# Reordering work across queues and engines: start-up loads, the SGU gate's value normalisation, and query/key statistics in the MLA head groups

A Trainium2 kernel in raw Bass, reviewed for correctness before it was run.

## The reference

~~~python
import math
import jax
import jax.numpy as jnp
from jax import lax
import numpy as np
D_MODEL = 1024
BATCH = 1
SEQ = 512
DEPTH = 2
DEC_BATCH = 1
DEC_SEQ = 64
PAST_LEN = 1024
CHUNK = 64
N_MIXERS = 2
N_A = (DEPTH + 1) // 2
N_B = DEPTH // 2
SGU_CHUNK = 128
D_SGU = 2 * D_MODEL
SGU_GROUP_DIM = 128
SGU_GROUPS = D_SGU // SGU_GROUP_DIM
N_HEADS = 16
Q_LORA = 384
KV_LORA = 256
NOPE_DIM = 64
ROPE_DIM = 32
V_DIM = 64
QK_DIM = NOPE_DIM + ROPE_DIM
ATTN_SCALE = 1.0 / math.sqrt(QK_DIM)
ROPE_BASE = 10000.0
Q_BLOCK = 128
D_FF = 4 * D_MODEL
EPS = 1e-6
NEG_INF = -1e30
kernel_name = 'streaming_sgu_mla_hybrid_step'
def rms_norm(x, g):
    xf = x.astype(jnp.float32)
    y = xf * lax.rsqrt(jnp.mean(xf * xf, axis=-1, keepdims=True) + EPS)
    return (y * g.astype(jnp.float32)).astype(x.dtype)
def rope(x, pos):
    half = ROPE_DIM // 2
    inv = ROPE_BASE ** (-jnp.arange(half, dtype=jnp.float32) / half)
    ang = pos.astype(jnp.float32)[:, None] * inv[None, :]
    ang = ang.reshape((ang.shape[0],) + (1,) * (x.ndim - 3) + (half,))
    cos, sin = jnp.cos(ang), jnp.sin(ang)
    xf = x.astype(jnp.float32)
    x1, x2 = xf[..., :half], xf[..., half:]
    return jnp.concatenate([x1 * cos - x2 * sin, x1 * sin + x2 * cos], axis=-1).astype(x.dtype)
def chunk_causal_mask(n):
    c = jnp.arange(n) // CHUNK
    return c[:, None] >= c[None, :]
def sgu_mixer(h, w_in, norm_g, w_s, b_s, w_out, rows):
    B, S, _ = h.shape
    z = jax.nn.gelu(h @ w_in, approximate=False)
    u, v = jnp.split(z, 2, axis=-1)
    v = rms_norm(v, norm_g)
    ws = w_s[:, :rows, :rows] * chunk_causal_mask(rows).astype(w_s.dtype)[None]
    vg = v.reshape(B, S // rows, rows, SGU_GROUPS, SGU_GROUP_DIM)
    mixed = jnp.einsum('gij,bcjgd->bcigd', ws, vg) + b_s[:, :rows].T[None, None, :, :, None]
    y = u * mixed.reshape(B, S, D_SGU)
    return y @ w_out, v
def mla_project(h, pos, w_in, q_norm_g, kv_norm_g, w_uq, q_nope_g, q_rope_g, k_rope_g):
    B, S, _ = h.shape
    a = h @ w_in
    c_q, c_kv, k_r = jnp.split(a, [Q_LORA, Q_LORA + KV_LORA], axis=-1)
    c_q = rms_norm(c_q, q_norm_g)
    c_kv = rms_norm(c_kv, kv_norm_g)
    k_r = rope(rms_norm(k_r, k_rope_g), pos)
    q = (c_q @ w_uq).reshape(B, S, N_HEADS, QK_DIM)
    q_nope = rms_norm(q[..., :NOPE_DIM], q_nope_g)
    q_rope = rope(rms_norm(q[..., NOPE_DIM:], q_rope_g), pos)
    return q_nope, q_rope, c_kv, k_r
def mla_expand(c_kv, w_ukv, k_nope_g):
    B, S, _ = c_kv.shape
    kv = (c_kv @ w_ukv).reshape(B, S, N_HEADS, NOPE_DIM + V_DIM)
    k_nope = rms_norm(kv[..., :NOPE_DIM], k_nope_g)
    return k_nope, kv[..., NOPE_DIM:]
def mla_attend(q_nope, q_rope, k_nope, k_rope, v, mask):
    s = (jnp.einsum('bqhd,bkhd->bhqk', q_nope, k_nope, preferred_element_type=jnp.float32)
         + jnp.einsum('bqhr,bkr->bhqk', q_rope, k_rope, preferred_element_type=jnp.float32)) * ATTN_SCALE
    if mask is not None:
        s = jnp.where(mask, s, NEG_INF)
    p = jax.nn.softmax(s, axis=-1).astype(v.dtype)
    return jnp.einsum('bhqk,bkhd->bqhd', p, v)
def mla_prompt_attention(q_nope, q_rope, k_nope, k_rope, v):
    B, S = q_nope.shape[:2]
    nq = S // Q_BLOCK
    qn_b = q_nope.reshape(B, nq, Q_BLOCK, N_HEADS, NOPE_DIM).transpose(1, 0, 2, 3, 4)
    qr_b = q_rope.reshape(B, nq, Q_BLOCK, N_HEADS, ROPE_DIM).transpose(1, 0, 2, 3, 4)
    k_chunk = jnp.arange(S) // CHUNK
    def one_block(args):
        bi, qn, qr = args
        q_chunk = (bi * Q_BLOCK + jnp.arange(Q_BLOCK)) // CHUNK
        mask = k_chunk[None, :] <= q_chunk[:, None]
        return mla_attend(qn, qr, k_nope, k_rope, v, mask[None, None])
    o = lax.map(one_block, (jnp.arange(nq), qn_b, qr_b))
    return o.transpose(1, 0, 2, 3, 4).reshape(B, S, N_HEADS * V_DIM)
def sqrelu_mlp(h, w_up, w_down):
    return jnp.square(jax.nn.relu(h @ w_up)) @ w_down
def setup_inputs(seed: int = 0) -> dict:
    key = jax.random.key(seed)
    ks = jax.random.split(key, 24)
    def nrm(k, shape, scale):
        return jax.random.normal(k, shape, jnp.float32) * scale
    def gain(k, shape):
        return 1.0 + 0.1 * jax.random.normal(k, shape, jnp.float32)
    return {
        'x_prompt': nrm(ks[0], (BATCH, SEQ, D_MODEL), 1.0),
        'x_sample': nrm(ks[1], (DEC_BATCH, DEC_SEQ, D_MODEL), 1.0),
        'cache_kv_latent': nrm(ks[2], (N_B, DEC_BATCH, PAST_LEN, KV_LORA), 1.0),
        'cache_k_rope': nrm(ks[3], (N_B, DEC_BATCH, PAST_LEN, ROPE_DIM), 1.0),
        'mix_norm_g': gain(ks[4], (DEPTH, D_MODEL)),
        'mlp_norm_g': gain(ks[5], (DEPTH, D_MODEL)),
        'sgu_w_in': nrm(ks[6], (N_A, D_MODEL, 2 * D_SGU), D_MODEL ** -0.5),
        'sgu_norm_g': gain(ks[7], (N_A, D_SGU)),
        'sgu_w_s': nrm(ks[8], (N_A, SGU_GROUPS, SGU_CHUNK, SGU_CHUNK), 0.5 * SGU_CHUNK ** -0.5),
        'sgu_b_s': gain(ks[9], (N_A, SGU_GROUPS, SGU_CHUNK)),
        'sgu_w_out': nrm(ks[10], (N_A, D_SGU, D_MODEL), D_SGU ** -0.5),
        'mla_w_in': nrm(ks[11], (N_B, D_MODEL, Q_LORA + KV_LORA + ROPE_DIM), D_MODEL ** -0.5),
        'mla_q_norm_g': gain(ks[12], (N_B, Q_LORA)),
        'mla_kv_norm_g': gain(ks[13], (N_B, KV_LORA)),
        'mla_w_uq': nrm(ks[14], (N_B, Q_LORA, N_HEADS * QK_DIM), Q_LORA ** -0.5),
        'mla_w_ukv': nrm(ks[15], (N_B, KV_LORA, N_HEADS * (NOPE_DIM + V_DIM)), KV_LORA ** -0.5),
        'mla_q_nope_g': gain(ks[16], (N_B, NOPE_DIM)),
        'mla_q_rope_g': gain(ks[17], (N_B, ROPE_DIM)),
        'mla_k_nope_g': gain(ks[18], (N_B, NOPE_DIM)),
        'mla_k_rope_g': gain(ks[19], (N_B, ROPE_DIM)),
        'mla_w_o': nrm(ks[20], (N_B, N_HEADS * V_DIM, D_MODEL), (N_HEADS * V_DIM) ** -0.5),
        'mlp_w_up': nrm(ks[21], (DEPTH, D_MODEL, D_FF), D_MODEL ** -0.5),
        'mlp_w_down': nrm(ks[22], (DEPTH, D_FF, D_MODEL), D_FF ** -0.5),
    }
def reference(x_prompt, x_sample, cache_kv_latent, cache_k_rope, mix_norm_g, mlp_norm_g,
              sgu_w_in, sgu_norm_g, sgu_w_s, sgu_b_s, sgu_w_out,
              mla_w_in, mla_q_norm_g, mla_kv_norm_g, mla_w_uq, mla_w_ukv,
              mla_q_nope_g, mla_q_rope_g, mla_k_nope_g, mla_k_rope_g, mla_w_o,
              mlp_w_up, mlp_w_down):
    n_prompt = x_prompt.shape[1]
    n_new = x_sample.shape[1]
    pos_prompt = jnp.arange(n_prompt)
    pos_sample = PAST_LEN + jnp.arange(n_new)
    xp, xs = x_prompt, x_sample
    lat_p, kr_p, lat_s, kr_s, sgu_v_s = [], [], [], [], []
    for i in range(DEPTH):
        j = i // N_MIXERS
        hp = rms_norm(xp, mix_norm_g[i])
        hs = rms_norm(xs, mix_norm_g[i])
        if i % N_MIXERS == 0:
            sgu_w = (sgu_w_in[j], sgu_norm_g[j], sgu_w_s[j], sgu_b_s[j], sgu_w_out[j])
            mp, _ = sgu_mixer(hp, *sgu_w, SGU_CHUNK)
            ms, v_new = sgu_mixer(hs, *sgu_w, n_new)
            sgu_v_s.append(v_new)
        else:
            proj = (mla_w_in[j], mla_q_norm_g[j], mla_kv_norm_g[j], mla_w_uq[j],
                    mla_q_nope_g[j], mla_q_rope_g[j], mla_k_rope_g[j])
            qn, qr, c, kr = mla_project(hp, pos_prompt, *proj)
            kn, v = mla_expand(c, mla_w_ukv[j], mla_k_nope_g[j])
            mp = mla_prompt_attention(qn, qr, kn, kr, v) @ mla_w_o[j]
            lat_p.append(c)
            kr_p.append(kr)
            qn, qr, c, kr = mla_project(hs, pos_sample, *proj)
            c_all = jnp.concatenate([cache_kv_latent[j], c], axis=1)
            kr_all = jnp.concatenate([cache_k_rope[j], kr], axis=1)
            kn, v = mla_expand(c_all, mla_w_ukv[j], mla_k_nope_g[j])
            o = mla_attend(qn, qr, kn, kr_all, v, None)
            ms = o.reshape(o.shape[0], n_new, N_HEADS * V_DIM) @ mla_w_o[j]
            lat_s.append(c)
            kr_s.append(kr)
        xp = xp + mp
        xs = xs + ms
        xp = xp + sqrelu_mlp(rms_norm(xp, mlp_norm_g[i]), mlp_w_up[i], mlp_w_down[i])
        xs = xs + sqrelu_mlp(rms_norm(xs, mlp_norm_g[i]), mlp_w_up[i], mlp_w_down[i])
    new_kv_latent_prompt = jnp.stack(lat_p)
    new_k_rope_prompt = jnp.stack(kr_p)
    new_kv_latent_sample = jnp.stack(lat_s)
    new_k_rope_sample = jnp.stack(kr_s)
    new_sgu_v_sample = jnp.stack(sgu_v_s)
    return (xp, xs, new_kv_latent_prompt, new_k_rope_prompt, new_kv_latent_sample, new_k_rope_sample, new_sgu_v_sample)
_drawn_inputs = setup_inputs
def setup_inputs(seed=0):
    import zlib
    import numpy as np
    out = dict(_drawn_inputs(seed))
    spreads = {}
    factors = {'cache_k_rope': 3.539,
     'mla_q_norm_g': 8.0,
     'mla_q_nope_g': 8.0,
     'mla_q_rope_g': 8.0,
     'mla_k_nope_g': 8.0}
    for name, (base, spread) in spreads.items():
        noise = np.random.default_rng([zlib.crc32(name.encode()), seed]).standard_normal(out[name].shape)
        drawn = base * np.exp(spread * noise) if base else spread * noise
        out[name] = jnp.asarray(drawn.astype(out[name].dtype))
    for name, factor in factors.items():
        out[name] = (out[name] * factor).astype(out[name].dtype)
    return out
~~~

## The kernel before

This version passed the check below.

Parts that the change does not touch are left out, as marked.

~~~python
from contextlib import ExitStack
import numpy as np
import concourse.bass as bass
from concourse import mybir
F32 = mybir.dt.float32
F32R = mybir.dt.float32r
ALU = mybir.AluOpType
ACT = mybir.ActivationFunctionType
AX_X = mybir.AxisListType.X
P = 128
D = 1024
KD = D // P
SEQ, DEC, PAST = 512, 64, 1024
T = SEQ + DEC
TH = T // 2
NT = 5
ROWS = [P] * 4 + [DEC]
CHUNK = 64
DS = 2 * D
GROUPS = DS // P
DFF = 4 * D
HEADS, NOPE, ROPE, VD = 16, 64, 32, 64
QK = NOPE + ROPE
QL, KL = 384, 256
KEYS = SEQ + PAST + DEC
KT_N = 13
SKEYS = PAST + DEC
EPS = 1e-6
MASKED = -1e30
SCALE = 1.0 / float(QK) ** 0.5
HG = 4
NG = HEADS // HG
UNIT = 1024
SLOTS = 4
SCRATCH = 26112
U_V = 0
U_SGU = 16
U_MLP0 = 48
U_IN = 112
U_GRP = 120
U_O = 136
U_MLP1 = 144
UNITS = 208
F_SGU, F_MLP0, F_O, F_MLP1 = 0, 32, 96, 104
B_SGU, B_MLP0, B_O, B_MLP1 = 0, 16, 48, 56
PROMPT = [("prompt", h, b) for h in range(HG) for b in range(4)]
ITEMS = PROMPT[:3] + [("sample", 0, 0), ("sample", 1, 0)] + PROMPT[3:]
NI = len(ITEMS)
SAMPLE_ITEM = 3
PIECES = []
# ... lines 51 to 55 left out
NP = len(PIECES)
EVEN_PIECES = (NP + 1) // 2
RING = 3
SCORE_BANK, PIECE_BANK, OUT_BANK = 0, 3, 6
OUTS = [("prompt", 0), ("sample", 0), ("prompt", 1), ("prompt", 2), ("sample", 1), ("prompt", 3)]
NO = len(OUTS)
# ... lines 62 to 84 left out
ORDER = attention_order()
ACT_ORDER = []
# ... lines 87 to 107 left out
SCORE_PLAN = score_banks()
def build_trunk(nc, xt, gains, stream, ws, bs, sgu_gcol, sgu_grow, cache_ct, cache_krt, lat_g, q_nope_g,
                q_rope_g, k_nope_g, rope_cs, mask_rows, out_x, out_kv, out_kr, out_v):
    with ExitStack() as ctx:
        sem_of = lambda name: ctx.enter_context(nc.semaphore(name))
# ... lines 113 to 133 left out
        LAT = QL + KL + ROPE
# ... lines 135 to 203 left out
        ps = ctx.enter_context(nc.psum_tensor("ps", [P, 8, 512], F32))
# ... lines 205 to 289 left out
        TILE_BANKS = (2, 0)
        STAT = 7
        SETUPS = 6
        CONSTS = 6
        def halves(a):
            return a.rearrange("p (n c) -> p n c", n=2)
        def tile_psum(slot):
            b = TILE_BANKS[slot]
            return ps[:, b:b + 2, 0:TH]
# ... lines 299 to 328 left out
            item, tiles = PIECES[p]
            w = len(tiles) * P
            eng.wait_ge(piece_turned, g * NP + (p + 1))
            if p >= RING:
                eng.wait_ge(pv_done, g * NP + (p - RING + 1))
            copy(turned[:, p % RING, 0:w], ps[:, PIECE_BANK + p % RING, 0:w]).then_inc(piece_set, 1)
        def piece_set(p):
            return piece_odd if p % 2 else piece_even
        def pieces_by(p):
            return NP - EVEN_PIECES if p % 2 else EVEN_PIECES
        block = ctx.enter_context(nc.Block())
        @block.sync
        def _(sp):
            for u in range(SLOTS):
                sp.dma_start(raw[:, u, :], stream[u]).then_inc(raw_loaded[u], 16)
            with sp.Fori(1, UNITS // SLOTS, 1) as i:
                for u in range(SLOTS):
                    sp.wait_ge(split_lo, (i - 1) * SLOTS + u + 1)
                    sp.dma_start(raw[:, u, :], stream[i * SLOTS + u]).then_inc(raw_loaded[u], 16)
        @block.gpsimd
        def _(pool):
            loads, units = pool.alloc_register("loads"), pool.alloc_register("units")
            nc.gpsimd.memset(ident[:], 0.0).then_inc(ident_zero, 1)
            nc.gpsimd.memset(ones[:], 1.0).then_inc(ones_set, 1)
            nc.gpsimd.memset(var_tok[:], 1.0).then_inc(set_up, 1)
            nc.gpsimd.memset(ss_v[:], 1.0).then_inc(set_up, 1)
            nc.gpsimd.memset(ss_lat[:], 1.0).then_inc(set_up, 1)
            nc.gpsimd.memset(ss_q[:], 1.0).then_inc(set_up, 1)
            nc.gpsimd.memset(ss_k[:], 1.0).then_inc(set_up, 1)
            pool.wait_ge(ident_zero, 1)
            nc.gpsimd.affine_select(out=ident[:], in_=ident[:], compare_op=ALU.not_equal, fill=1.0, base=0,
                                    pattern=[[-1, P]], channel_multiplier=1).then_inc(ident_set, 1)
            def split(u, n, i, first=False):
# ... lines 362 to 366 left out
                pool.wait_ge(raw_loaded[u], 16 if first else loads)
                nc.gpsimd.tensor_scalar(w_hi[:, u, :], raw[:, u, :], 1.0, 0.0, ALU.mult, ALU.add).then_inc(split_hi, 1)
                pool.wait_ge(split_hi, n + 1)
                nc.gpsimd.tensor_tensor(w_lo[:, u, :], raw[:, u, :], w_hi[:, u, :].bitcast(F32),
# ... lines 371 to 388 left out
            with pool.Fori(0, NG, 1) as g:
# ... lines 390 to 400 left out
                for tiles, rows in ((slice(0, 4), P), (slice(4, 5), DEC)):
                    nc.gpsimd.tensor_tensor(q_tok[0:rows, tiles, :, NOPE:QK], rope_a[0:rows, tiles],
                                            rope_b[0:rows, tiles], ALU.add).then_inc(q_ready, 1)
                for u in range(SLOTS):
                    split(u, g * SLOTS + (U_GRP + SLOTS + u), g + (U_GRP + SLOTS) // SLOTS)
# ... lines 406 to 409 left out
        def _(pe):
# ... lines 411 to 431 left out
            H = (h_hi, h_lo)
            HID = (hid_hi, hid_lo)
# ... lines 434 to 476 left out
            with pe.Fori(0, 2, 1) as half:
# ... lines 478 to 480 left out
                with pe.Fori(0, 2, 1) as i:
                    for u in range(4):
# ... lines 483 to 486 left out
                        pe.wait_ge(tok_read, 10 + 20)
                        pe.wait_ge(vn_ready, g * 2 + 2)
                        pe.wait_ge(mix_read, g * 2 + 2)
                        b = 4 + 2 * (u % 2)
# ... lines 491 to 553 left out
            def head_group(g, first):
# ... lines 555 to 586 left out
                for j in range(KT_N):
                    r = key_rows(j)
                    keys = slice(key_at(j), key_at(j) + r)
                    if j >= 4:
                        pe.wait_ge(k_ready, g * KT_N + (j - 3))
                    elif j == 3:
                        pe.wait_ge(q_read, g * NT + NT)
                    elif j and not first:
                        pe.wait_ge(hid_ready, g * 2 + B_O)
                    for k in range(2):
                        w = slice(k * 512, (k + 1) * 512)
                        last = three(ps[0:r, key_bank(j), :], cT_hi[:, k, keys], cT_lo[:, k, keys],
                                     w_hi[:, 3, w], w_lo[:, 3, w], k == 0, k == 1)
                    last.then_inc(kv_done if j < KT_N - 1 else unit_done, 1)
                    if j >= 3:
                        turn_keys(j - 3)
# ... lines 603 to 626 left out
                def score(i):
                    _, a, blk = ITEMS[i]
                    (bank,), (before,) = SCORE_PLAN[("score", i)]
                    if before is None:
                        pe.wait_ge(qT_set, g * NT + NT)
                        if bank == SCORE_BANK + 2:
                            pe.wait_ge(k_ready, g * KT_N + (KT_N - 1))
                    elif before[0] == "gather":
                        pe.wait_ge(hid_ready, g * 2 + (B_O + 1))
# ... lines 636 to 643 left out
                def score_samples():
                    pe.wait_ge(kT_set, g * KT_N + KT_N)
                    for pair in range(2):
                        def part(pair, hh, kt, width):
# ... lines 648 to 710 left out
                if first:
                    pe.wait_ge(rows_loaded, 48)
                pe.wait_ge(kT_set, g * KT_N + 4)
                for step, n in ORDER:
                    if step == "score":
# ... lines 716 to 736 left out
        def _(dve):
            def norm_stats(s):
                dve.wait_ge(stat_summed, s + 1)
                nc.vector.tensor_scalar(var_tok[:, 0:4], ps[:, STAT, 0:4], 1.0 / D, EPS, ALU.mult,
                                        ALU.add).then_inc(var_set, 1)
                nc.vector.tensor_scalar(var_tok[0:DEC, 4:5], ps[0:DEC, STAT, 4:5], 1.0 / D, EPS, ALU.mult,
                                        ALU.add).then_inc(var_set, 1)
                dve.wait_ge(var_set, 2 * s + 2)
                nc.vector.reciprocal(inv_tok[:], var_tok[:]).then_inc(inv_set, 1)
            def norm_diagonal(s):
                dve.wait_ge(rms_set, s + 1)
# ... lines 748 to 752 left out
            def clear_sums():
                nc.vector.memset(sq_sum[:], 0.0).then_inc(sq_added, 1)
            def next_operand(m, slot, s):
                dve.wait_ge(h_hi_set, m + (8 * s + 1))
                xm, hm, lm = x[:, ds(m, 1), :], h_hi[:, ds(m, 1), :], h_lo[:, ds(m, 1), :]
                nc.vector.scalar_tensor_tensor(out=lm, in0=xm, scalar=gains_sb[:, s, ds(m, 1)],
                                               in1=hm.bitcast(F32), op0=ALU.mult,
                                               op1=ALU.subtract).then_inc(h_ready, 1)
                dve.wait_ge(x_sq, m + (8 * s + 1))
                dve.wait_ge(sq_added, m + (9 * s + 1))
                nc.vector.tensor_tensor(sq_sum[:], sq_sum[:], act_t[:, slot, :], ALU.add).then_inc(sq_added, 1)
            def add_to_x(u, m, f, n):
                dve.wait_ge(unit_done, n + 1)
                dve.wait_ge(tile_read, f + 2)
                xm = x[:, ds(m, 1), :].rearrange("p o (n c) -> p (o n) c", n=2)
                nc.vector.tensor_tensor(xm, tile_psum(u % 2), xm, ALU.add).then_inc(tile_read, 1)
            nc.vector.memset(ws_sb[CHUNK:P, :, 0:CHUNK], 0.0).then_inc(set_up, 1)
            dve.wait_ge(gains_loaded, 16)
            clear_sums()
            for k in range(KD):
                next_operand(k, k % 2, 0)
            dve.wait_ge(set_up, SETUPS)
            dve.wait_ge(ident_set, 1)
            norm_stats(0)
            norm_diagonal(0)
            dve.wait_ge(const_loaded, 16 * CONSTS)
            dve.wait_ge(ss_v_set, 4 * NT)
            nc.vector.reduce_sum(ss_v1[:], ss_v[:], AX_X).then_inc(rms_v_step, 1)
            dve.wait_ge(rms_v_step, 1)
            nc.vector.tensor_scalar(ss_v1[:], ss_v1[:], 1.0 / DS, EPS, ALU.mult, ALU.add).then_inc(rms_v_step, 1)
            dve.wait_ge(rms_v_step, 2)
            nc.vector.reciprocal(ss_v1[:], ss_v1[:]).then_inc(rms_v_step, 1)
            dve.wait_ge(rms_v_set, 1)
            dve.wait_ge(rms_bc_set, 2)
            def gate(half):
                dve.wait_ge(half_loaded, half * 48 + 48)
                with dve.Fori(0, 2, 1) as i:
                    for u in range(4):
                        slot = u % 2
                        m = i * 4 + u
                        g = i * 4 + (half * 8 + u)
                        f = i * 4 + (half * 16 + u)
                        for tiles, r in ((slice(0, 4), P), (slice(4, 5), DEC)):
                            n = tiles.stop - tiles.start
                            nc.vector.tensor_tensor(vn[0:r, slot, tiles, :], v[0:r, tiles, ds(g * P, P)],
                                                    rms_v[0:r, tiles].unsqueeze(2).broadcast_to([r, n, P]),
                                                    ALU.mult).then_inc(vn_ready, 1)
                        dve.wait_ge(unit_done, f + (U_SGU + 1))
                        nc.vector.tensor_tensor(halves(act_t[:, slot, :]), tile_psum(slot), halves(rms_bc[:]),
                                                ALU.mult).then_inc(tile_read, 1)
                        dve.wait_ge(mix_done, g + 1)
                        b = 4 + 2 * slot
                        bias = b_bc[:, ds(m, 1), :]
                        nc.vector.scalar_tensor_tensor(
                            out=mixed[:, 0:SEQ].rearrange("p (c i) -> p c i", c=4),
                            in0=ps[:, b, :].rearrange("p (c i) -> p c i", c=4), scalar=sgu_g[:, ds(g, 1)],
                            in1=bias.broadcast_to([P, 4, P]), op0=ALU.mult, op1=ALU.add).then_inc(mix_read, 1)
                        nc.vector.scalar_tensor_tensor(
                            out=mixed[:, SEQ:T].unsqueeze(1), in0=ps[:, b + 1:b + 2, 0:DEC],
                            scalar=sgu_g[:, ds(g, 1)], in1=bias[:, :, 0:DEC], op0=ALU.mult,
                            op1=ALU.add).then_inc(mix_read, 1)
                        dve.wait_ge(u_set, g + 1)
                        dve.wait_ge(mix_read, g * 2 + 6)
                        nc.vector.tensor_tensor(mixed[:], mixed[:], act_t[:, slot, :], ALU.mult).then_inc(y_set, 1)
                        dve.wait_ge(hid_hi_set, g + 1)
                        nc.vector.tensor_tensor(hid_lo[:, ds(m, 1), :], mixed[:].unsqueeze(1),
                                                hid_hi[:, ds(m, 1), :].bitcast(F32),
                                                ALU.subtract).then_inc(hid_ready, 1)
            def project_back(f0, n0, last_s=None):
# ... lines 822 to 829 left out
            gate(0)
            nc.vector.scalar_tensor_tensor(out=v_out[:], in0=v[0:DEC, 4, :], scalar=rms_v[0:DEC, 4:5],
                                           in1=v_out[:], op0=ALU.mult, op1=ALU.mult).then_inc(v_out_set, 1)
            project_back(8, U_SGU + 8)
            gate(1)
# ... lines 835 to 858 left out
            half = ROPE // 2
            nc.vector.memset(krr[:, :, 0:NOPE], 0.0).then_inc(krr_step, 1)
            nc.vector.scalar_tensor_tensor(out=gq_col[0:NOPE, :], in0=gq_col[0:NOPE, :], scalar=SCALE,
                                           in1=gk_col[0:NOPE, :], op0=ALU.mult, op1=ALU.mult).then_inc(gq_step, 1)
            nc.vector.memset(gq_col[NOPE:QK, :], SCALE).then_inc(gq_step, 1)
            nc.vector.tensor_tensor(cs_q[:, 0], cs_sb[:, 0], gq_row[:].unsqueeze(1).broadcast_to([P, NT, ROPE]),
                                    ALU.mult).then_inc(gq_step, 1)
# ... lines 866 to 875 left out
            def norm_latents(which, steps, roots, sums_wanted):
                parts = [(0, QL), (QL, KL), (QL + KL, ROPE)]
                dve.wait_ge(ss_lat_set, sums_wanted)
                for w in which:
                    nc.vector.tensor_scalar(ss_lat[:, w, :], ss_lat[:, w, :], 1.0 / parts[w][1], EPS, ALU.mult,
                                            ALU.add).then_inc(lat_step, 1)
                dve.wait_ge(lat_step, steps + len(which))
                lo, hi = which[0], which[-1] + 1
                nc.vector.reciprocal(ss_lat[:, lo:hi, :], ss_lat[:, lo:hi, :]).then_inc(lat_step, 1)
                dve.wait_ge(rms_lat_set, roots)
                for w in which:
# ... lines 887 to 903 left out
            def rotate_rope_key():
                dve.wait_ge(lat_ready, 3 * NT)
                for tiles, r in ((slice(0, 4), P), (slice(4, 5), DEC)):
                    k_in = lat[0:r, tiles, QL + KL:QL + KL + ROPE]
                    a, b = rope_a[0:r, tiles, 0, :], rope_b[0:r, tiles, 0, :]
                    nc.vector.tensor_tensor(a, k_in, cs_sb[0:r, 0, tiles, :], ALU.mult).then_inc(krr_step, 1)
                    nc.vector.tensor_tensor(b[:, :, 0:half], k_in[:, :, half:ROPE], cs_sb[0:r, 1, tiles, 0:half],
                                            ALU.mult).then_inc(krr_step, 1)
                    nc.vector.tensor_tensor(b[:, :, half:ROPE], k_in[:, :, 0:half], cs_sb[0:r, 1, tiles, half:ROPE],
                                            ALU.mult).then_inc(krr_step, 1)
                dve.wait_ge(krr_step, 7)
                for tiles, r in ((slice(0, 4), P), (slice(4, 5), DEC)):
                    nc.vector.tensor_tensor(krr[0:r, tiles, NOPE:QK], rope_a[0:r, tiles, 0, :],
                                            rope_b[0:r, tiles, 0, :], ALU.add).then_inc(krr_step, 1)
            norm_latents((0,), 0, 1, NT)
            split_latents(range(0, NT))
            norm_latents((1, 2), 2, 2, 3 * NT)
            def gather(pair, g):
                kt = g * 2 + pair
                prompt, sample = gather_psum(pair)
                dve.wait_ge(hid_hi_set, kt + (B_O + 1))
                nc.vector.tensor_tensor(hid_lo[:, ds(kt, 1), 0:SEQ], prompt,
                                        hid_hi[:, ds(kt, 1), 0:SEQ].bitcast(F32), ALU.subtract)
                nc.vector.tensor_tensor(hid_lo[:, ds(kt, 1), SEQ:T], sample,
                                        hid_hi[:, ds(kt, 1), SEQ:T].bitcast(F32), ALU.subtract).then_inc(hid_ready, 1)
            dve.wait_ge(gq_step, 5)
            def head_group(g, first):
                if first:
                    split_latents(range(NT, 2 * NT))
                    rotate_rope_key()
                else:
                    gather(1, g - 1)
                for t in range(NT):
                    r = ROWS[t]
                    dve.wait_ge(q_sq_set, g * NT + (t + 1))
                    nc.vector.reduce_sum(ss_q[0:r, t].rearrange("p h s -> p (h s)"),
                                         q_sq[0:r, t % 2, :].rearrange("p (s c) -> p s c", c=ROPE),
                                         AX_X).then_inc(q_step_d, 1)
                dve.wait_ge(q_step_d, g * 9 + 5)
                nc.vector.tensor_tensor(ss_q2[:], ss_q[:, :, :, 0], ss_q[:, :, :, 1], ALU.add).then_inc(q_step_d, 1)
                dve.wait_ge(q_step_d, g * 9 + 6)
                nc.vector.tensor_scalar(ss_q[:, :, :, 0:2], ss_q2[:].unsqueeze(3).broadcast_to([P, NT, HG, 2]),
                                        1.0 / NOPE, EPS, ALU.mult, ALU.add).then_inc(q_step_d, 1)
                nc.vector.tensor_scalar(ss_q[:, :, :, 2], ss_q[:, :, :, 2], 1.0 / ROPE, EPS, ALU.mult,
                                        ALU.add).then_inc(q_step_d, 1)
                dve.wait_ge(q_step_d, g * 9 + 8)
                nc.vector.reciprocal(ss_q[:], ss_q[:]).then_inc(q_step_d, 1)
                def norm_keys(j):
                    r = key_rows(j)
                    dve.wait_ge(rms_k_set, g * KT_N + (j + 1))
                    if j >= 3:
                        dve.wait_ge(k_turned, g * KT_N + (j - 2))
                    nc.vector.tensor_tensor(
                        k_norm[0:r, j % 3], ps[0:r, key_bank(j), 0:HG * NOPE].rearrange("p (h c) -> p h c", h=HG),
                        rms_k[0:r, j % 2].unsqueeze(2).broadcast_to([r, HG, NOPE]), ALU.mult).then_inc(k_ready, 1)
                def take_queries(t):
                    r = ROWS[t]
                    dve.wait_ge(q_turned, g * NT + (t + 1))
                    nc.vector.tensor_scalar(
                        qT[0:QK, :, cols(t)], ps[0:QK, t % 2, :].rearrange("p (h c) -> p h c", h=HG)[:, :, 0:r],
                        gq_col[0:QK, 0:1], None, ALU.mult).then_inc(qT_set, 1)
                for j in range(KT_N):
                    r = key_rows(j)
                    base = g * (3 * KT_N) + 3 * j
                    dve.wait_ge(k_sq_set, g * KT_N + (j + 1))
                    nc.vector.reduce_sum(ss_k[0:r, j % 2], k_sq[0:r, j % 2].rearrange("p (h c) -> p h c", h=HG),
                                         AX_X).then_inc(k_step, 1)
                    if j >= 1:
                        norm_keys(j - 1)
                    dve.wait_ge(k_step, base + 1)
                    nc.vector.tensor_scalar(ss_k[:, j % 2], ss_k[:, j % 2], 1.0 / NOPE, EPS, ALU.mult,
                                            ALU.add).then_inc(k_step, 1)
                    dve.wait_ge(k_step, base + 2)
                    nc.vector.reciprocal(ss_k[:, j % 2], ss_k[:, j % 2]).then_inc(k_step, 1)
                    if 7 <= j < 7 + NT:
                        take_queries(j - 7)
                norm_keys(KT_N - 1)
                def row_max(i, scores):
                    dve.wait_ge(scored, g * NI + (i + 1))
                    at = stat_of(i)
                    nc.vector.reduce_max(neg_max[:, at:at + 1], scores, AX_X, negate=True).then_inc(max_set, 1)
                for step, n in ORDER:
                    if step == "score":
                        w = (ITEMS[n][2] + 1) * P
                        row_max(n, ps[:, SCORE_PLAN[(step, n)][0][0], 0:w])
                    elif step == "samples":
                        row_max(SAMPLE_ITEM, sample_scores(0))
                        dve.wait_ge(probs_set, g * NI + (SAMPLE_ITEM + 1))
                        row_max(SAMPLE_ITEM + 1, sample_scores(1))
                    elif step == "turn" and n % 2:
                        take_piece(dve, nc.vector.tensor_copy, n, g, piece_odd)
                    elif step == "pv":
                        item, tiles = PIECES[n]
                        kind, a, blk = ITEMS[item]
# ... lines 998 to 1002 left out
                        dve.wait_ge(probs_set, g * NI + (item + 1))
                        nc.vector.reciprocal(inv_sums[:, i0:end], sums[:, i0:end]).then_inc(inv_sums_set, 1)
                        dve.wait_ge(inv_sums_set, g * NO + (o + 1))
                        dve.wait_ge(pv_done, g * NP + (n + 1))
                        if kind == "prompt":
                            at = (a % 2) * VD
                            nc.vector.tensor_tensor(
                                o_tok[:, a // 2, 0:4, at:at + VD],
                                ps[:, out_bank(o), 0:4 * VD].rearrange("p (b c) -> p b c", b=4),
                                inv_sums[:, i0:end].unsqueeze(2).broadcast_to([P, 4, VD]),
                                ALU.mult).then_inc(o_read, 1)
                        else:
                            nc.vector.tensor_scalar(o_tok[0:DEC, a, 4, 0:VD], ps[0:DEC, out_bank(o), 0:VD],
                                                    inv_sums[0:DEC, i0:end], None, ALU.mult)
                            nc.vector.tensor_scalar(o_tok[0:DEC, a, 4, VD:2 * VD], ps[DEC:2 * DEC, out_bank(o), 0:VD],
                                                    inv_sums[DEC:2 * DEC, i0:end], None,
                                                    ALU.mult).then_inc(o_read, 1)
                    elif step == "gather":
                        gather(n, g)
            head_group(0, True)
            with dve.Fori(1, NG, 1) as g:
                head_group(g, False)
            gather(1, NG - 1)
            project_back(F_O, U_O, last_s=3)
            mlp(F_MLP1, U_MLP1, B_MLP1, 3, 2, None)
        @block.scalar
        def _(act):
            act.dma_start(gains_sb[:], gains).then_inc(gains_loaded, 16)
            for k in range(KD):
                act.dma_start(x[:, k, :], xt[:, k, :]).then_inc(x_loaded[k], 16)
            for dst, src in ((sgu_g[:], sgu_gcol),
                             (v_out[:], sgu_grow.partition_broadcast(DEC)),
                             (gq_row[:], q_rope_g.partition_broadcast(P)),
                             (gq_col[0:NOPE, :], q_nope_g), (gk_col[0:NOPE, :], k_nope_g),
                             (cs_sb[:], rope_cs)):
                act.dma_start(dst, src).then_inc(const_loaded, 16)
            def load_half(half):
                at = slice(8 * half, 8 * half + 8)
                act.dma_start(ws_sb[0:CHUNK, :, :], ws[0:CHUNK, at, :]).then_inc(half_loaded, 16)
                act.dma_start(ws_sb[CHUNK:P, :, CHUNK:P], ws[CHUNK:P, at, CHUNK:P]).then_inc(half_loaded, 16)
                act.dma_start(b_bc[:], bs[at, :].partition_broadcast(P)).then_inc(half_loaded, 16)
            load_half(0)
            def operand_and_square(m, slot, s):
                nc.scalar.activation(h_hi[:, ds(m, 1), :], x[:, ds(m, 1), :], ACT.Copy,
                                     scale=gains_sb[:, s, ds(m, 1)]).then_inc(h_hi_set, 1)
                nc.scalar.activation(act_t[:, slot, :].unsqueeze(1), x[:, ds(m, 1), :], ACT.Square).then_inc(x_sq, 1)
            def norm_root(s):
                act.wait_ge(inv_set, s + 1)
                nc.scalar.activation(rms_tok[:], inv_tok[:], ACT.Sqrt).then_inc(rms_set, 1)
            def norm_take(n):
                act.wait_ge(rms_spread, n + 1)
                nc.scalar.copy(rms_bc[:, 0:SEQ], ps[:, 5, :]).then_inc(rms_bc_set, 1)
                nc.scalar.copy(rms_bc[:, SEQ:T], ps[:, 6, 0:DEC]).then_inc(rms_bc_set, 1)
            act.wait_ge(gains_loaded, 16)
            for k in range(KD):
                act.wait_ge(x_loaded[k], 16)
                if k >= 2:
                    act.wait_ge(sq_added, k)
                operand_and_square(k, k % 2, 0)
            norm_root(0)
            norm_take(0)
            act.wait_ge(rms_set, 1)
            act.wait_ge(set_up, SETUPS)
            with act.Fori(0, 2, 1) as c2:
                for parity in range(2):
                    c = c2 * 2 + parity
                    for t in range(NT):
                        r = ROWS[t]
                        if t < NT - 1:
                            act.wait_ge(tok_done, c * 4 + (t + 1))
                        else:
                            act.wait_ge(unit_done, c * 4 + 4)
                        vc = v[0:r, t, ds(c * 512, 512)]
                        nc.scalar.activation(vc, ps[0:r, bank_of(parity, t), :], ACT.Gelu,
                                             scale=rms_tok[0:r, t:t + 1]).then_inc(tok_read, 1)
                        act.wait_ge(tok_read, c * 5 + (10 + t + 1))
                        nc.scalar.activation(junk[0:r, :], vc, ACT.Square,
                                             accum_out=ss_v[0:r, t, ds(c, 1)]).then_inc(ss_v_set, 1)
            act.wait_ge(rms_v_step, 3)
            nc.scalar.activation(rms_v[:], ss_v1[:], ACT.Sqrt).then_inc(rms_v_set, 1)
            def gate(half):
                with act.Fori(0, 2, 1) as i:
                    for u in range(4):
# ... lines 1086 to 1089 left out
                        act.wait_ge(y_set, g + 1)
                        nc.scalar.copy(hid_hi[:, ds(m, 1), :], mixed[:].unsqueeze(1)).then_inc(hid_hi_set, 1)
            def operands(s, f0):
                with act.Fori(0, 2, 1) as i:
# ... lines 1094 to 1100 left out
            act.wait_ge(v_out_set, 1)
            act.dma_start(out_v, v_out[:]).then_inc(stored, 16)
            gate(1)
            operands(1, 24)
            def mlp(f0, b0, n_sq, s, spread_n, last_s):
                norm_root(s)
                norm_take(spread_n)
                with act.Fori(0, 4, 1) as q:
                    with act.Fori(0, 2, 1) as i:
                        for u in range(4):
# ... lines 1111 to 1114 left out
                            act.wait_ge(hid_sq, q * 8 + m + (n_sq + 1))
                            nc.scalar.copy(hid_hi[:, ds(m, 1), :], act_t[:, u % 2, :].unsqueeze(1)).then_inc(
                                hid_hi_set, 1)
                if last_s is not None:
                    operands(last_s, f0 + 56)
            mlp(F_MLP0, B_MLP0, 0, 1, 1, 2)
            act.dma_start(cache_raw[:], cache_ct).then_inc(cache_loaded, 16)
            act.dma_start(lat_g_bc[:], lat_g.partition_broadcast(P)).then_inc(cache_loaded, 16)
            act.wait_ge(cache_loaded, 32)
            for k in range(2):
# ... lines 1125 to 1160 left out
            act.dma_start(kT[NOPE:QK, :, SEQ:SEQ + PAST],
                          cache_krt.unsqueeze(1).broadcast_to([ROPE, HG, PAST])).then_inc(rows_loaded, 16)
            act.dma_start(kT[QK:QK + 1, :, 0:SEQ], mask_rows[0:1]).then_inc(rows_loaded, 16)
            act.dma_start(qT[QK:QK + 1, :, 0:SEQ], mask_rows[1:2]).then_inc(rows_loaded, 16)
            def take_rope_key():
                act.wait_ge(kr_turned, 1)
                nc.scalar.copy(kT[NOPE:QK, :, 0:SEQ],
                               ps[NOPE:QK, 0:1, :].broadcast_to([ROPE, HG, SEQ])).then_inc(kr_set, 1)
                act.wait_ge(kr_turned, 2)
                nc.scalar.copy(kT[NOPE:QK, :, SEQ + PAST:KEYS],
                               ps[NOPE:QK, 1:2, 0:DEC].broadcast_to([ROPE, HG, DEC])).then_inc(kr_set, 1)
                act.wait_ge(lat_ready, 3 * NT)
                act.wait_ge(krr_step, 9)
# ... lines 1174 to 1176 left out
                act.dma_start(out_kr[0:SEQ, :].rearrange("(t p) c -> p t c", p=P),
                              krr[:, 0:4, NOPE:QK]).then_inc(stored, 16)
                act.dma_start(out_kr[SEQ:T, :], krr[0:DEC, 4, NOPE:QK]).then_inc(stored, 16)
            def gather(pair, g):
                kt = g * 2 + pair
# ... lines 1182 to 1184 left out
                nc.scalar.copy(hid_hi[:, ds(kt, 1), 0:SEQ], prompt)
                nc.scalar.copy(hid_hi[:, ds(kt, 1), SEQ:T], sample).then_inc(hid_hi_set, 1)
            def head_group(g, first):
                if first:
# ... lines 1189 to 1191 left out
                for t in range(NT):
# ... lines 1193 to 1197 left out
                    if t >= 2:
                        act.wait_ge(q_step_d, g * 9 + (t - 1))
                    nc.scalar.activation(q_sq[0:r, t % 2, :], ps[0:r, t, 0:HG * QK], ACT.Square).then_inc(q_sq_set, 1)
                    nc.scalar.copy(q_tok[0:r, t].rearrange("p h c -> p (h c)"),
                                   ps[0:r, t, 0:HG * QK]).then_inc(q_read, 1)
                def key_root(j):
                    act.wait_ge(k_step, g * (3 * KT_N) + (3 * j + 3))
                    nc.scalar.activation(rms_k[:, j % 2], ss_k[:, j % 2], ACT.Sqrt).then_inc(rms_k_set, 1)
                def take_keys(j):
                    r = key_rows(j)
                    act.wait_ge(k_turned, g * KT_N + (j + 1))
                    for hh in range(2):
                        to = kT[0:NOPE].rearrange("p (a b) n -> p a b n", b=2)[:, :, hh, key_at(j):key_at(j) + r]
                        last = nc.scalar.copy(to, ps[hh * NOPE:(hh + 1) * NOPE, 3 + j % 2, 0:2 * P].rearrange(
                            "p (a c) -> p a c", a=2)[:, :, 0:r])
                    last.then_inc(kT_set, 1)
                for j in range(KT_N):
                    r = key_rows(j)
                    b = key_bank(j)
                    if j < KT_N - 1:
                        act.wait_ge(kv_done, g * (KT_N - 1) + (j + 1))
                    else:
                        act.wait_ge(unit_done, g * 4 + (U_GRP + 4))
                    if j >= 2:
                        act.wait_ge(k_step, g * (3 * KT_N) + (3 * (j - 2) + 1))
                    nc.scalar.activation(k_sq[0:r, j % 2, :], ps[0:r, b, 0:HG * NOPE], ACT.Square).then_inc(k_sq_set, 1)
                    if j >= 1:
                        key_root(j - 1)
                    nc.scalar.copy(vals[0:r, j, :], ps[0:r, b, HG * NOPE:512]).then_inc(vals_set, 1)
                    if j == 0:
                        act.wait_ge(q_step_d, g * 9 + 9)
                        nc.scalar.activation(rms_q[:], ss_q[:], ACT.Sqrt).then_inc(rms_q_set, 1)
                    if j >= 4:
                        take_keys(j - 4)
                    if first and j == 5:
                        take_rope_key()
                key_root(KT_N - 1)
                take_keys(KT_N - 4)
                def exponentials(i, dst, src):
                    act.wait_ge(max_set, g * NI + (i + 1))
                    at = stat_of(i)
                    nc.scalar.activation(dst, src, ACT.Exp, bias=neg_max[:, at:at + 1],
                                         accum_out=sums[:, at:at + 1]).then_inc(probs_set, 1)
                for step, n in ACT_ORDER:
                    if step == "score":
                        _, a, blk = ITEMS[n]
                        i = 4 * a + blk
                        w = (blk + 1) * P
                        if i >= RING:
                            before = max(p for p, (item, _) in enumerate(PIECES) if item == ITEMS.index(PROMPT[i - RING]))
                            act.wait_ge(piece_turned, g * NP + (before + 1))
                        exponentials(n, probs[:, i % RING, 0:w], ps[:, SCORE_PLAN[(step, n)][0][0], 0:w])
                    elif step == "samples":
                        for pair in range(2):
                            exponentials(SAMPLE_ITEM + pair, probs_s[:, pair, :], sample_scores(pair))
                    elif step == "key":
                        take_keys(n)
                    elif step == "turn" and n % 2 == 0:
                        take_piece(act, nc.scalar.copy, n, g, piece_even)
                    elif step == "gather":
                        gather(n, g)
            head_group(0, True)
# ... lines 1260 to 1264 left out
            with act.Fori(0, KD, 1) as m:
                act.wait_ge(tile_read, m + (F_MLP1 + 56 + 3))
                act.dma_start(out_x[:, ds(m, 1), :], x[:, ds(m, 1), :]).then_inc(stored, 16)
            act.wait_ge(stored, 16 * (5 + KD))
def _units(*blocks):
    out = []
# ... lines 1271 to 1325 left out
def kernel(**inputs):
# ... lines 1327 to 1352 left out
    for name, value in arrays.items():
        arrays[name] = value = np.ascontiguousarray(value)
        args[name] = nc.dram_tensor(name, value.shape, mybir.dt.from_np(value.dtype), kind="ExternalInput").ap()
    for name, shape in outs.items():
        args[name] = nc.dram_tensor(name, shape, F32, kind="ExternalOutput").ap()
# ... lines 1358 to 1364 left out
~~~

## The change

The change aims to shorten waits without changing any arithmetic. Odd blocks of `x` load from the sync queue while the scalar queue loads the even ones, and the constants and first-half gate weights are issued only after the first operands are made. In the gate, the vector engine normalises the next group's `v` before it waits for the current group's mix. In each head group the query statistics are threaded through the first key tile's chain, the query root moves to key tile 1, and each turned key tile is evacuated one iteration earlier.

~~~diff
--- before.py
+++ after.py
@@ -340,8 +340,9 @@
         @block.sync
         def _(sp):
             for u in range(SLOTS):
                 sp.dma_start(raw[:, u, :], stream[u]).then_inc(raw_loaded[u], 16)
+                sp.dma_start(x[:, 2 * u + 1, :], xt[:, 2 * u + 1, :]).then_inc(x_loaded[2 * u + 1], 16)
             with sp.Fori(1, UNITS // SLOTS, 1) as i:
                 for u in range(SLOTS):
                     sp.wait_ge(split_lo, (i - 1) * SLOTS + u + 1)
                     sp.dma_start(raw[:, u, :], stream[i * SLOTS + u]).then_inc(raw_loaded[u], 16)
@@ -783,24 +784,29 @@
             dve.wait_ge(rms_v_step, 2)
             nc.vector.reciprocal(ss_v1[:], ss_v1[:]).then_inc(rms_v_step, 1)
             dve.wait_ge(rms_v_set, 1)
             dve.wait_ge(rms_bc_set, 2)
+            def norm_v(g, slot):
+                for tiles, r in ((slice(0, 4), P), (slice(4, 5), DEC)):
+                    n = tiles.stop - tiles.start
+                    nc.vector.tensor_tensor(vn[0:r, slot, tiles, :], v[0:r, tiles, ds(g * P, P)],
+                                            rms_v[0:r, tiles].unsqueeze(2).broadcast_to([r, n, P]),
+                                            ALU.mult).then_inc(vn_ready, 1)
             def gate(half):
                 dve.wait_ge(half_loaded, half * 48 + 48)
                 with dve.Fori(0, 2, 1) as i:
                     for u in range(4):
                         slot = u % 2
                         m = i * 4 + u
                         g = i * 4 + (half * 8 + u)
                         f = i * 4 + (half * 16 + u)
-                        for tiles, r in ((slice(0, 4), P), (slice(4, 5), DEC)):
-                            n = tiles.stop - tiles.start
-                            nc.vector.tensor_tensor(vn[0:r, slot, tiles, :], v[0:r, tiles, ds(g * P, P)],
-                                                    rms_v[0:r, tiles].unsqueeze(2).broadcast_to([r, n, P]),
-                                                    ALU.mult).then_inc(vn_ready, 1)
+                        if u == 0:
+                            norm_v(g, slot)
                         dve.wait_ge(unit_done, f + (U_SGU + 1))
                         nc.vector.tensor_tensor(halves(act_t[:, slot, :]), tile_psum(slot), halves(rms_bc[:]),
                                                 ALU.mult).then_inc(tile_read, 1)
+                        if u < 3:
+                            norm_v(g + 1, 1 - slot)
                         dve.wait_ge(mix_done, g + 1)
                         b = 4 + 2 * slot
                         bias = b_bc[:, ds(m, 1), :]
                         nc.vector.scalar_tensor_tensor(
@@ -938,17 +944,22 @@
                     dve.wait_ge(q_sq_set, g * NT + (t + 1))
                     nc.vector.reduce_sum(ss_q[0:r, t].rearrange("p h s -> p (h s)"),
                                          q_sq[0:r, t % 2, :].rearrange("p (s c) -> p s c", c=ROPE),
                                          AX_X).then_inc(q_step_d, 1)
-                dve.wait_ge(q_step_d, g * 9 + 5)
-                nc.vector.tensor_tensor(ss_q2[:], ss_q[:, :, :, 0], ss_q[:, :, :, 1], ALU.add).then_inc(q_step_d, 1)
-                dve.wait_ge(q_step_d, g * 9 + 6)
-                nc.vector.tensor_scalar(ss_q[:, :, :, 0:2], ss_q2[:].unsqueeze(3).broadcast_to([P, NT, HG, 2]),
-                                        1.0 / NOPE, EPS, ALU.mult, ALU.add).then_inc(q_step_d, 1)
-                nc.vector.tensor_scalar(ss_q[:, :, :, 2], ss_q[:, :, :, 2], 1.0 / ROPE, EPS, ALU.mult,
-                                        ALU.add).then_inc(q_step_d, 1)
-                dve.wait_ge(q_step_d, g * 9 + 8)
-                nc.vector.reciprocal(ss_q[:], ss_q[:]).then_inc(q_step_d, 1)
+                def query_step(n):
+                    if n == 0:
+                        dve.wait_ge(q_step_d, g * 9 + 5)
+                        nc.vector.tensor_tensor(ss_q2[:], ss_q[:, :, :, 0], ss_q[:, :, :, 1],
+                                                ALU.add).then_inc(q_step_d, 1)
+                    elif n == 1:
+                        dve.wait_ge(q_step_d, g * 9 + 6)
+                        nc.vector.tensor_scalar(ss_q[:, :, :, 0:2], ss_q2[:].unsqueeze(3).broadcast_to([P, NT, HG, 2]),
+                                                1.0 / NOPE, EPS, ALU.mult, ALU.add).then_inc(q_step_d, 1)
+                        nc.vector.tensor_scalar(ss_q[:, :, :, 2], ss_q[:, :, :, 2], 1.0 / ROPE, EPS, ALU.mult,
+                                                ALU.add).then_inc(q_step_d, 1)
+                    else:
+                        dve.wait_ge(q_step_d, g * 9 + 8)
+                        nc.vector.reciprocal(ss_q[:], ss_q[:]).then_inc(q_step_d, 1)
                 def norm_keys(j):
                     r = key_rows(j)
                     dve.wait_ge(rms_k_set, g * KT_N + (j + 1))
                     if j >= 3:
@@ -969,13 +980,19 @@
                     nc.vector.reduce_sum(ss_k[0:r, j % 2], k_sq[0:r, j % 2].rearrange("p (h c) -> p h c", h=HG),
                                          AX_X).then_inc(k_step, 1)
                     if j >= 1:
                         norm_keys(j - 1)
+                    else:
+                        query_step(0)
                     dve.wait_ge(k_step, base + 1)
                     nc.vector.tensor_scalar(ss_k[:, j % 2], ss_k[:, j % 2], 1.0 / NOPE, EPS, ALU.mult,
                                             ALU.add).then_inc(k_step, 1)
+                    if j == 0:
+                        query_step(1)
                     dve.wait_ge(k_step, base + 2)
                     nc.vector.reciprocal(ss_k[:, j % 2], ss_k[:, j % 2]).then_inc(k_step, 1)
+                    if j == 0:
+                        query_step(2)
                     if 7 <= j < 7 + NT:
                         take_queries(j - 7)
                 norm_keys(KT_N - 1)
                 def row_max(i, scores):
@@ -1027,22 +1044,15 @@
             mlp(F_MLP1, U_MLP1, B_MLP1, 3, 2, None)
         @block.scalar
         def _(act):
             act.dma_start(gains_sb[:], gains).then_inc(gains_loaded, 16)
-            for k in range(KD):
+            for k in range(0, KD, 2):
                 act.dma_start(x[:, k, :], xt[:, k, :]).then_inc(x_loaded[k], 16)
-            for dst, src in ((sgu_g[:], sgu_gcol),
-                             (v_out[:], sgu_grow.partition_broadcast(DEC)),
-                             (gq_row[:], q_rope_g.partition_broadcast(P)),
-                             (gq_col[0:NOPE, :], q_nope_g), (gk_col[0:NOPE, :], k_nope_g),
-                             (cs_sb[:], rope_cs)):
-                act.dma_start(dst, src).then_inc(const_loaded, 16)
             def load_half(half):
                 at = slice(8 * half, 8 * half + 8)
                 act.dma_start(ws_sb[0:CHUNK, :, :], ws[0:CHUNK, at, :]).then_inc(half_loaded, 16)
                 act.dma_start(ws_sb[CHUNK:P, :, CHUNK:P], ws[CHUNK:P, at, CHUNK:P]).then_inc(half_loaded, 16)
                 act.dma_start(b_bc[:], bs[at, :].partition_broadcast(P)).then_inc(half_loaded, 16)
-            load_half(0)
             def operand_and_square(m, slot, s):
                 nc.scalar.activation(h_hi[:, ds(m, 1), :], x[:, ds(m, 1), :], ACT.Copy,
                                      scale=gains_sb[:, s, ds(m, 1)]).then_inc(h_hi_set, 1)
                 nc.scalar.activation(act_t[:, slot, :].unsqueeze(1), x[:, ds(m, 1), :], ACT.Square).then_inc(x_sq, 1)
@@ -1058,8 +1068,15 @@
                 act.wait_ge(x_loaded[k], 16)
                 if k >= 2:
                     act.wait_ge(sq_added, k)
                 operand_and_square(k, k % 2, 0)
+            for dst, src in ((sgu_g[:], sgu_gcol),
+                             (v_out[:], sgu_grow.partition_broadcast(DEC)),
+                             (gq_row[:], q_rope_g.partition_broadcast(P)),
+                             (gq_col[0:NOPE, :], q_nope_g), (gk_col[0:NOPE, :], k_nope_g),
+                             (cs_sb[:], rope_cs)):
+                act.dma_start(dst, src).then_inc(const_loaded, 16)
+            load_half(0)
             norm_root(0)
             norm_take(0)
             act.wait_ge(rms_set, 1)
             act.wait_ge(set_up, SETUPS)
@@ -1223,17 +1240,16 @@
                     nc.scalar.activation(k_sq[0:r, j % 2, :], ps[0:r, b, 0:HG * NOPE], ACT.Square).then_inc(k_sq_set, 1)
                     if j >= 1:
                         key_root(j - 1)
                     nc.scalar.copy(vals[0:r, j, :], ps[0:r, b, HG * NOPE:512]).then_inc(vals_set, 1)
-                    if j == 0:
+                    if j == 1:
                         act.wait_ge(q_step_d, g * 9 + 9)
                         nc.scalar.activation(rms_q[:], ss_q[:], ACT.Sqrt).then_inc(rms_q_set, 1)
-                    if j >= 4:
-                        take_keys(j - 4)
+                    if j >= 3:
+                        take_keys(j - 3)
                     if first and j == 5:
                         take_rope_key()
                 key_root(KT_N - 1)
-                take_keys(KT_N - 4)
                 def exponentials(i, dst, src):
                     act.wait_ge(max_set, g * NI + (i + 1))
                     at = stat_of(i)
                     nc.scalar.activation(dst, src, ACT.Exp, bias=neg_max[:, at:at + 1],
~~~

## The check

The check is the build for the chip, then a run in the instruction-level simulator with its race detector on. The run must end, and the outputs must be finite and agree with the reference within bounds. The ways it can end:

A. it passes
B. a data race: two accesses to the same memory (SBUF, PSUM or DRAM) that nothing orders, a PSUM bank conflict among them
C. a semaphore race: a wait that different increments can meet, or an increment or clear that is not ordered with a wait and can change what the wait sees
D. deadlock or hang: instructions wait on each other for ever, whether the build finds the cycle, the simulator stops, or the run times out
E. NaN or inf turns up in an output or on the way
F. wrong values: finite, but they differ from the reference by more than the check allows
G. a read of memory that was never written or still holds another tile's data, or an access out of bounds
H. the build refuses the kernel: no space, an operand or instruction that the hardware rules do not allow, or a check of the builder such as low-precision accumulation
I. the chip stops the program with an error

## The review, before the run

**Start-up loads.** The sync loop with `2 * u + 1` covers blocks 1, 3, 5 and 7. The scalar loop `range(0, KD, 2)` covers 0, 2, 4 and 6. Each block has its own `x_loaded[k]`, raised once to 16, and ScalarE waits on it before `operand_and_square`. VectorE reads `x` only after `h_hi_set`. Safe.

**Deferred constants.** VectorE waits `const_loaded, 16 * CONSTS` (six DMAs) and `half_loaded, half * 48 + 48` (three DMAs per half). The ScalarE loop that now comes first waits only on `x_loaded` and `sq_added`, after the wait for `gains_loaded`. VectorE reaches its constant wait after `norm_diagonal(0)`, so there is no cycle. The `ws_sb` memset covers `[CHUNK:P, :, 0:CHUNK]`, disjoint from both weight DMAs.

**Gate: `vn` slots.** Each trip still makes four calls: `norm_v(g)` at u = 0, then `norm_v(g + 1, 1 - slot)` for u = 0, 1, 2. Each adds 2, in group order, so PE's `vn_ready, g * 2 + 2` still means group g is written.

The new write at group g lands in the slot that mix g-1 read. VectorE waited `mix_done, g` one iteration earlier. At u = 0 of a new trip that wait came from u = 3 of the trip before. One iteration of slack is gone, but `mix_done` must follow every matmul of its group, because VectorE reads banks `b` and `b + 1` right after it. The largest index is 4 + 8 + 2 + 1 = 15, ending at column 2048 = `DS`.

**Query statistics.** `q_step_d` still gains 5 + 1 + 2 + 1 = 9 per group. Waits of 5, 6 and 8 precede the three steps, so each same-engine read after write has its wait.

Step 0 now sits behind `k_sq_set` for tile 0. That needs only kv tile 0, which does not need `rms_q`. ScalarE takes the root at j = 1, after `key_root(0)`, whose `k_step` 3 comes from VectorE's j = 0. VectorE then runs `query_step(2)` without waiting on ScalarE, so the 9 arrives.

`q_sq` reuse by the next group is still covered by the wait for 9. `ss_q` is rewritten only after the next group's `q_sq_set`, later in ScalarE order than the root. The Pool engine's use of `rope_a` still follows the rotation through `rms_q_set`.

**Key evacuation.** Before, j = 4..12 took tiles 0..8 and a trailing call took 9. Now j = 3..12 take 0..9. The set is the same, so `kT_set` and the "key" entries in `ACT_ORDER` still fit.

At iteration j ScalarE waits for `turn_keys(j-3)`, which PE issues after kv j.
- kv j needs `k_ready` j-3, and the turn needs tile j-3 normalised. VectorE does that in iteration j-2 with `key_root(j-3)`, already issued.
- At j = 3, `q_read` is complete before the kv matmul that precedes the turn.
- At j = 12, `take_keys(9)` now precedes `key_root(12)`. The turn of tile 9 depends on `norm_keys(9)` in iteration 10, not on root 12.
- `take_queries(t)` runs in VectorE iteration 7+t. A query turn waiting on the release of its bank two tiles earlier needs VectorE iteration 5+t. That needs ScalarE's square and root of that iteration, both placed before `take_keys`. No cycle appears.

Banks 3 and 4 alternate, and an earlier evacuation only releases them sooner. Writing `kT` at j = 3 is safe against the previous group's scores, since ScalarE has already consumed every score of that group.

**Least trusted place.** The three-engine interlock around `take_keys(j - 3)`, together with the `k_sq` write of tile 1, which no longer follows the wait for `q_step_d` 9. The bodies of `turn_keys` and the query turns, and the buffer declarations, are not shown. `k_sq` tile 0 was already written without that wait, which suggests nothing relied on it.

Shapes, dtypes and arithmetic are unchanged.

A 0.89, B 0.04, C 0.01, D 0.03, E 0.005, F 0.01, G 0.005, H 0.005, I 0.005.

Forecast: A

## The result

The version failed with a data race.

~~~text
RaceCondition: Single-core race (core 0)
WRITE(mixed_75) without proper synchronization with prior op READ(mixed_75) which is DVE instruction #38, but this WRITE is only synchronized with DVE instructions through #37.
Prior Instruction I-5978 : DVE TensorTensor out=[dt.float32r@hid_lo_55_set:R[DVE_tmp_5985][[4608, 128], [1, 576]]] in=[dt.float32@mixed_75_set:[[576, 128], [1, 576]], dt.float32@hid_hi_54_set:R[DVE_tmp_5983][[4608, 128], [1, 576]]] op=AluOpType.subtract  update:S[hid_ready]++1
Current Instruction I-6008 : DVE TensorScalarPtr out=[dt.float32@mixed_75_set:[[576, 128], [1, 512]]] in=[dt.float32@ps_set+3072:[[4096, 128], [1, 512]], dt.float32@sgu_g_92_set:R[DVE_tmp_6011][[16, 128], [1, 1]], dt.float32@b_bc_68_set:R[DVE_tmp_6013][[1024, 128], [0, 4], [1, 128]]] op0=AluOpType.mult reverse0=False op1=AluOpType.add reverse1=False apply_transpose=False is_tensor_scalar_addr=False is_scalar_tensor_tensor=True is_tensor_tensor_scan=False negate_second_output=False  update:S[mix_read]++1
~~~

## The repair

A later version passed the same check. Against the failing version:

~~~diff
--- before.py
+++ after.py
@@ -801,18 +801,20 @@
                         f = i * 4 + (half * 16 + u)
                         if u == 0:
                             norm_v(g, slot)
                         dve.wait_ge(unit_done, f + (U_SGU + 1))
                         nc.vector.tensor_tensor(halves(act_t[:, slot, :]), tile_psum(slot), halves(rms_bc[:]),
                                                 ALU.mult).then_inc(tile_read, 1)
                         if u < 3:
                             norm_v(g + 1, 1 - slot)
                         dve.wait_ge(mix_done, g + 1)
+                        if u:
+                            dve.wait_ge(hid_ready, g)
                         b = 4 + 2 * slot
                         bias = b_bc[:, ds(m, 1), :]
                         nc.vector.scalar_tensor_tensor(
                             out=mixed[:, 0:SEQ].rearrange("p (c i) -> p c i", c=4),
                             in0=ps[:, b, :].rearrange("p (c i) -> p c i", c=4), scalar=sgu_g[:, ds(g, 1)],
                             in1=bias.broadcast_to([P, 4, P]), op0=ALU.mult, op1=ALU.add).then_inc(mix_read, 1)
                         nc.vector.scalar_tensor_tensor(
                             out=mixed[:, SEQ:T].unsqueeze(1), in0=ps[:, b + 1:b + 2, 0:DEC],
                             scalar=sgu_g[:, ds(g, 1)], in1=bias[:, :, 0:DEC], op0=ALU.mult,
~~~

## Why

**The fault.** `mixed` is a single buffer that every group uses again. In one gate iteration the VectorE writes it twice with `scalar_tensor_tensor` and multiplies it in place (`.then_inc(y_set, 1)`). It then reads it for the last time in the `hid_lo` subtraction (`.then_inc(hid_ready, 1)`). The next iteration's first `scalar_tensor_tensor` overwrites it. The checker does not accept program order on one engine as ordering this write after that read. A wait that covers the subtraction, or an explicit drain, must come between it and the write.

**Before the change.** No line stated such an edge, but a path existed:

- Iteration g began with the two `vn_ready` instructions, which follow the subtraction of g-1 on VectorE.
- PE waited `pe.wait_ge(vn_ready, g * 2 + 2)` before mix g.
- VectorE waited `dve.wait_ge(mix_done, g + 1)` before writing `mixed`.

`mix_done` for g therefore proved that the `vn` instructions of g had finished, and with them the earlier subtraction.

**After the change.** For u < 3, `norm_v(g + 1, 1 - slot)` sits ahead of `dve.wait_ge(mix_done, g + 1)` in iteration g. It is thus ahead of that iteration's subtraction. The order on VectorE is now: `norm_v(g + 1)`, write `mixed` for g, multiply, subtract for g, then in iteration g+1 the `act_t` product, `norm_v(g + 2)` if that iteration's u is below 3, the wait on `mix_done`, and the write of `mixed`. The `mix_done` of g+1 now proves only VectorE work up to `norm_v(g + 1)`, which is older than the subtraction of g.

**The message.** The prior instruction is the subtraction into `hid_lo`, #38. The current one is the write of `mixed` from `ps_set+3072`. 3072 / 512 is bank 6, and `b = 4 + 2 * slot` gives slot 1, so u is odd. "Only synchronized ... through #37" fits the wait just before the subtraction, `dve.wait_ge(hid_hi_set, g + 1)`. The ScalarE copy behind that semaphore waits for `y_set`, so the wait covers the in-place multiply. The multiply is the instruction immediately before the subtraction.

**The repair.** `dve.wait_ge(hid_ready, g)` under `if u:` states the missing edge. In the gate `hid_ready` rises once per group, and `B_MLP0` = 16 for sixteen groups agrees. The value g therefore means the subtractions of groups 0 to g-1 are done. The wait cannot deadlock, since those subtractions were issued earlier on the same engine. One wait covers both writes of `mixed`.

At u = 0 no wait is needed. `norm_v(g, slot)` is still called at the top of the iteration, after the previous subtraction, so the old path through `vn_ready` and `mix_done` still holds. The repair is a true ordering edge and silences nothing.

The split `x` loads, the later constants, `query_step` and `take_keys(j - 3)` all stay in the version that passed. They have no part in this failure.

**Not settled.** Whether another edge would serve as well was not run.

## On a chip

Harm on a chip looks unlikely: the TensorE and PSUM pages call VectorE's queue strict FIFO, and the code puts at least the `act_t` product (at u = 1 and 2 also two `norm_v` instructions) between the read and the overwrite. The VectorE page's measurement of stale data between consecutive instructions is for same-engine read-after-write, and it says one intervening operation removed it; it gives no measurement for this write-after-read case, so this is an inference and no chip run is shown.

## The review in hindsight

What went wrong is an omission under "Gate: `vn` slots". The sentence there is right for `vn`: "One iteration of slack is gone, but `mix_done` must follow every matmul of its group, because VectorE reads banks `b` and `b + 1` right after it." That closes the reuse of `vn` and stops there. The review followed the buffer that the moved lines write and never listed `mixed`, which those lines protected indirectly.

It did not check whether VectorE's order with itself was affected there. For the query statistics it did apply the rule that same-engine dependences need waits, but only to a read after a write.

The printed code was enough. Within an iteration, the first write of `mixed` is preceded only by waits on `unit_done` and `mix_done`. Asking which VectorE instruction `mix_done` for g+1 proves finished gives `norm_v(g + 1)`, now placed before the subtraction of g. No printed VectorE line before the write waited on `hid_ready`. The "Least trusted place" pointed at the key pipeline instead.

## What to carry to other kernels

When a producer is hoisted earlier, its semaphore can prove less about its own engine. List every later access that relied on the old position through a round trip such as `vn_ready` to `mix_done`, including buffers the moved lines never touch. For a single-buffered scratch tile, name the wait that orders its next first write after its last read, even when both run on one engine. If none remains, wait on the last reader's own semaphore.
